# A change to a kernel

A Trainium2 kernel in raw Bass. Each change is traced through the code before it is run; then its result is given, and at the end why.

## The inputs

From the reference program:

~~~python
D_MODEL = 1024
BATCH = 1
SEQ = 256
DEPTH = 1
MEM_LEN = 256
D_MIX = D_MODEL
D_RWKV = D_MIX // 2
D_CONV = D_MIX - D_RWKV
RWKV_HEAD = 64
RWKV_HEADS = D_RWKV // RWKV_HEAD
CONV_WIDTH = 31
DECAY_LORA = 64
AAA_LORA = 64
MV_LORA = 32
GATE_LORA = 128
XA_HEADS = 4
XA_HEAD_DIM = D_MODEL // XA_HEADS
D_FF = -(-8 * D_MODEL // (3 * 256)) * 256
RMS_EPS = 1e-6
LN_EPS = 1e-5
GN_EPS = 64e-5
DECAY_SCALE = math.exp(-0.5)
N_RWKV_COLS = 3 * D_RWKV + DECAY_LORA + AAA_LORA + GATE_LORA
N_IN_FIRST = 2 * D_CONV + N_RWKV_COLS
N_IN_REST = N_IN_FIRST + MV_LORA
DEPTH_2 = 2
N_MIXERS = 2
N_A_LAYERS = (DEPTH_2 + N_MIXERS - 1) // N_MIXERS
N_B_LAYERS = DEPTH_2 // N_MIXERS
ATTN_HEAD_DIM = 128
ATTN_HEADS = D_MODEL // ATTN_HEAD_DIM
MOBA_BLOCK = 256
MOBA_TOPK = 3
Q_CHUNK = 128
ROPE_THETA = 10000.0
SSM_EXPAND = 2
SSM_D_INNER = SSM_EXPAND * D_MODEL
SSM_HEAD_DIM = 64
SSM_HEADS = SSM_D_INNER // SSM_HEAD_DIM
SSM_GROUPS = 8
SSM_HEADS_PER_GROUP = SSM_HEADS // SSM_GROUPS
def setup_inputs(seed=0):
    out = dict(first_inputs(seed))
    for name, value in second_inputs(seed + 1).items():
        if name != "x":
            out[name + "_2"] = value
    return out
def setup_inputs(seed=0):
    import zlib
    import numpy as np
    out = dict(_drawn_inputs(seed))
    spreads = {}
    factors = {'conv_ln_b': 3.551,
     'k_k': 7.281,
     'lnx_b': 4.956,
     'ffn1_norm_2': 3.38,
     'ffn2_norm_2': 3.835,
     'attn_q_norm_2': 8.0,
     'attn_k_norm_2': 8.0,
     'ssm_conv_b_2': 4.496,
     'ssm_norm_2': 8.103}
    for name, (base, spread) in spreads.items():
        noise = np.random.default_rng([zlib.crc32(name.encode()), seed]).standard_normal(out[name].shape)
        drawn = base * np.exp(spread * noise) if base else spread * noise
        out[name] = __import__('jax').numpy.asarray(drawn.astype(out[name].dtype))
    for name, factor in factors.items():
        out[name] = (out[name] * factor).astype(out[name].dtype)
    return out
~~~

## The kernel

This version passes the check below. Parts that the changes do not touch are left out, as marked.

~~~python
import math
from collections import namedtuple
from contextlib import ExitStack
import concourse.bass as bass
from concourse import mybir
F32 = mybir.dt.float32
F32R = mybir.dt.float32r
I32 = mybir.dt.int32
ALU = mybir.AluOpType
ACT = mybir.ActivationFunctionType
AX = mybir.AxisListType
P = 128
T = 256
TT = T // P
D = 1024
KC = D // P
FF = 2816
NB = FF // 256
HD = 64
CK = 64
NCK = T // CK
G = 8
R = 3
H = 4
LOOP = 12
# ... lines 26 to 32 stand in the diff
    FIRST[_name] = _n
    _n += _count
NSLOTS = _n
PCOLS = [("gain", 80), ("ssm_norm", 16), ("mu", 14), ("w0", 4), ("a0", 4), ("k_k", 4), ("k_a", 4), ("r_k", 4),
         ("lnx_g", 4), ("lnx_b", 4), ("conv_w", 124), ("conv_b", 4), ("ln_g", 4), ("ln_b", 4),
         ("sconv_w", 128), ("sconv_b", 32), ("wa_up", 512), ("g_up", 512), ("w_dt", 256)]
PROWS = [("q_gain", 128), ("k_gain", 128), ("dt_bias", 32), ("a_log", 32),
         ("d_skip", 32)]
CCOLS = [("ident", 128), ("pair", 128), ("ones", 128), ("upper", 128), ("future", 128),
         ("s_lt_t", 64), ("s_le_t", 64), ("eye64", 64), ("off1T", 64), ("off", 384), ("inv_freq", 64), ("zeros", 64)]
def offsets(table):
    at, out = 0, {}
    for name, width in table:
        out[name] = (at, width)
        at += width
    return out, at
PAT, NP_ = offsets(PCOLS)
RAT, NR_ = offsets(PROWS)
CAT, NC_ = offsets(CCOLS)
def build_program(nc, W, cols, rows, post_gains, consts, x_in, mem_in, pos_in, out):
    with ExitStack() as ctx:
# ... lines 54 to 60 left out
        h_hi = sb("h_hi", KC * T, F32R)[:].rearrange("p (c t) -> p c t", c=KC)
        h_lo = sb("h_lo", KC * T, F32R)[:].rearrange("p (c t) -> p c t", c=KC)
# ... lines 63 to 81 left out
        PS = ctx.enter_context(nc.psum_tensor("PS", [P, 8, 512], F32))
        def pc(name, i=0, n=1):
            at = PAT[name][0] + i
            return ptab[:, at:at + n]
        def row(name):
            at, w = RAT[name]
            return rtab[:, at:at + w]
        def cn(name, i=0, n=None):
            at, w = CAT[name]
            n = w if n is None else n
            return ctab[:, at + i:at + i + n]
        ident = cn("ident")
# ... lines 94 to 130 left out
        RU, U = v_f[:, 0:512], v_f[:, 512:1024]
# ... lines 132 to 153 left out
        xsT = xsT_r.rearrange("p (c t) -> p c t", c=16)
        y_s = xsT_r.rearrange("p (t d) -> p t d", t=TT)
        bcT = region(o, 4096).rearrange("p (c t) -> p c t", c=16); o += 4096
        xtok_r = region(o, 4096); o += 4096
        xtok = xtok_r.rearrange("p (t d) -> p t d", t=TT)
        z_r = region(o, 4096); o += 4096
        z_s = z_r.rearrange("p (t d) -> p t d", t=TT)
        Btok = region(o, 1024).rearrange("p (g n) -> p g n", g=G); o += 1024
# ... lines 162 to 168 left out
        junk = region(o, 256); o += 256
# ... lines 170 to 172 left out
        dta_r, dt_, dte, aexp = sm(64), sm(64), sm(64), sm(32)
        dta = dta_r.rearrange("p (t h) -> p t h", t=TT)
        nacs, dec0, eacs = sm(64), sm(32), sm(32)
        cvar, cstd, crstd, bst, bag = sm(2), sm(2), sm(2), sm(12), sm(4)
        ymean, ynvar, ynstd, ynrstd = sm(16), sm(16), sm(16), sm(16)
        ysms, ysstd, ysr = sm(16), sm(16), sm(16)
# ... lines 179 to 193 left out
        S = namedtuple("Signals", NAMES)(*[sem(n) for n in NAMES])
        loaded = [sem(f"loaded{r}") for r in range(R)]
        def done(eng, name, slot, i=0):
            eng.wait_ge(S.half_done, LOOP * i + 2 * (FIRST[name] + slot) + 2)
        def ffn_half(f, kind, b):
            at = {"G": 3 * b - 1 if b else 0, "U": 3 * b if b else 1, "D": 3 * b + 4 if b < NB - 1 else 32}[kind]
# ... lines 200 to 203 left out
        def _(pool):
# ... lines 205 to 247 left out
            pool.wait_ge(S.rows_loaded, 16)
            pool.wait_ge(S.sT_ready, 10)
# ... lines 250 to 252 left out
            def gate(n):
# ... lines 254 to 256 left out
                tt(y, y, z_s[:, t, g * 256:(g + 1) * 256], ALU.mult).then_inc(S.g_yev, 1)
# ... lines 258 to 295 left out
        def _(pe):
            mm = nc.tensor.matmul
            def norm(k, src=xn):
                pe.wait_ge(S.xn_ready, 4 * k + 2)
                for c in range(KC):
                    if c == 2:
                        pe.wait_ge(S.xn_ready, 4 * k + 4)
                    for t in range(TT):
                        at = c % 2 * 256 + t * P
# ... lines 305 to 311 left out
            def feat_half(n, bank, j, i=0, normed=None):
                pe.wait_ge(S.lo_ready, LOOP * i + n + 1)
                for c in range(KC):
                    if normed is not None and c % 2 == 0:
                        pe.wait_ge(S.hT_ready, 8 * normed + c + 2)
# ... lines 317 to 320 left out
            def feat_slot(n, bank, i=0, normed=None):
                feat_half(n, bank, 0, i, normed)
                feat_half(n + 1, bank, 1, i)
            def rows_half(n, hi, lo, bank, start, stop, i=0, last_of_x=False):
                pe.wait_ge(S.lo_ready, LOOP * i + n + 1)
                for t in range(TT):
                    ts = slice(t * P, (t + 1) * P)
# ... lines 328 to 334 left out
            def rows_matrix(name, bank, n=4, first=0, normed=None, last_of_x=False):
                for j in range(2 * n):
                    if normed is not None:
                        pe.wait_ge(S.hT_ready, 8 * normed + j + 1)
                    rows_half(2 * (FIRST[name] + first) + j, h_hi[:, j % KC, :], h_lo[:, j % KC, :], bank, j == 0,
                              j == 2 * n - 1, 0, last_of_x and j == 2 * n - 1)
# ... lines 341 to 362 left out
            def attention(a, src_q, src_k, src_v, dtiles, first, causal):
# ... lines 364 to 379 left out
                def transposed(h):
                    pe.wait_ge(S.prob_ready, 4 * a + h + 1)
                    for m in range(2):
                        for t in range(TT):
                            if causal and m > t:
                                continue
                            at = m * T + t * P
# ... lines 387 to 389 left out
                def output(h):
                    pe.wait_ge(S.probT_ready, 4 * a + h + 1)
                    for j in range(dtiles):
                        c = (first + h) * dtiles + j
                        o_ = h * dtiles + j
                        at = o_ % 2 * T
# ... lines 396 to 409 left out
            for n in range(11):
# ... lines 411 to 413 left out
                if n == 2:
                    pe.wait_ge(S.lora_ready, 3)
                    for q, rows_ in enumerate((slice(0, 64), slice(64, 128))):
                        for c in range(4):
                            at = PAT["wa_up"][0] + c * P
# ... lines 419 to 534 left out
            for c in range(4):
                for t in range(TT):
                    at = c % 2 * T + t * P
# ... lines 538 to 540 left out
            def mixed_rows(js):
                for j in js:
                    pe.wait_ge(S.yf_ready, [1, 1, 1, 1, 2, 2, 3, 3][j])
                    rows_half(2 * FIRST["w_out"] + j, h_hi[:, j, :], h_lo[:, j, :], 0, j == 0, j == 7, 0, j == 7)
            mixed_rows(range(4))
            pe.wait_ge(S.yn_ready, 2)
            for c in range(4):
                for t in range(TT):
                    at = c % 2 * T + t * P
                    last = nc.tensor.transpose(PS[:, 4 + c // 2, at:at + P], Y[:, t, c * P:(c + 1) * P], ident)
# ... lines 551 to 554 left out
            for n in range(4):
                if n == 0:
                    pe.wait_ge(S.hT_ready, 16)
                if n >= 2:
                    pe.wait_ge(S.kmT_ready, n - 1)
                feat_slot(2 * (FIRST["km"] + n), 4 + n % 2)
            pe.wait_ge(S.x_part, 4)
            rows_matrix("vm", 0)
# ... lines 563 to 565 left out
            for n in range(4):
                feat_slot(2 * (FIRST["wq"] + n), n, 0, None if n else 2)
# ... lines 568 to 570 left out
            rows_matrix("wo", 4, last_of_x=True)
# ... lines 572 to 576 left out
            rows_matrix("q", 0, normed=5)
            rows_matrix("k", 4)
            pe.wait_ge(S.qk_evac, 4)
            rows_matrix("v", 0)
            for q, src in enumerate((q_r, k_r)):
# ... lines 582 to 586 left out
                s3 = src.rearrange("p (t d) -> p t d", t=TT)
                for h in range(8):
                    for t in range(TT):
                        at = h % 2 * T + t * P
                        last = nc.tensor.transpose(PS[:, 4 + h // 2, at:at + P], s3[:, t, h * P:(h + 1) * P], ident)
                last.then_inc(S.qkT_done, 1)
            pe.wait_ge(S.qkT_ready, 8)
            pe.wait_ge(S.v_ready, 4)
            pe.wait_ge(S.rounded_ready, 1)
            attention(1, qT, kT2, v2, 1, 0, True)
            pe.wait_ge(S.o_ready, 6)
            attention(2, qT, kT2, v2, 1, 4, True)
            pe.wait_ge(S.o_ready, 8)
            rows_matrix("attn_o", 4, last_of_x=True)
            norm(6)
            ffn(2)
# ... lines 603 to 645 stand in the diff
                if n >= 2:
                    pe.wait_ge(S.g_lt, n - 1)
                    pe.wait_ge(S.g_w, n - 1)
                mm(PS[:, b, :], ident_r, future_r.unsqueeze(1).broadcast_to([P, 4, P]), start=True, stop=False)
                for r in range(4):
                    h = 4 * g + r
                    for part in (dta_hi, dta_lo):
                        mm(PS[:, b, r * P:(r + 1) * P], part[:, t, h:h + 1].broadcast_to([P, P]), upper_r,
                           start=False, stop=r == 3 and part is dta_lo)
                mm(PS[:, 2 + b, 0:P], bcT[:, g, t * P:(t + 1) * P], bcT[:, 8 + g, t * P:(t + 1) * P],
                   start=True, stop=True).then_inc(S.g_cb, 1)
            def back(n):
                g, t, b = n // 2, n % 2, n % 2
                if t == 0:
# ... lines 660 to 662 left out
                    mm(PS[:, 6, 0:256], Btok[:, g, :], xdec[:, g % 2, :], start=True, stop=True).then_inc(S.g_st, 1)
                else:
# ... lines 665 to 667 left out
                    mm(PS[:, 7, 0:256], bcT[:, 8 + g, P:T], stT[:, g % 2, :], start=True, stop=True)
# ... lines 669 to 672 left out
                for r in range(4):
                    last = mm(PS[:, 4 + b, r * 64:(r + 1) * 64], Wd[:, b, r, :], xdt[:, b, r * 64:(r + 1) * 64],
# ... lines 675 to 677 left out
            for n in range(2 * G):
                if n + 1 < 2 * G:
                    front(n + 1)
                back(n)
            def out_transposes(n):
                pe.wait_ge(S.ysn_ready, 2 * n + 2)
                for j in range(2):
                    for t in range(TT):
                        c = 2 * n + j
                        last = nc.tensor.transpose(PS[:, n % 4, j * T + t * P:j * T + (t + 1) * P],
                                                   y_s[:, t, c * P:(c + 1) * P], ident)
# ... lines 689 to 691 left out
            for n in range(8):
                pe.wait_ge(S.ysT_ready, 2 * n + 2)
                for j in range(2):
                    c = (2 * n + j) % KC
                    rows_half(2 * (FIRST["ssm_out"] + n) + j, h_hi[:, c, :], h_lo[:, c, :], 4, n == 0 and j == 0,
# ... lines 697 to 702 left out
        def _(act):
            A = nc.scalar.activation
            cursor = [0]
            def split(last, i=0):
                while cursor[0] <= min(last, 2 * NSLOTS - 1):
                    n = cursor[0]
                    if n % 2 == 0:
                        act.wait_ge(loaded[n // 2 % R], i * (16 * LOOP // 2 // R) + 16 * (n // 2 // R + 1))
                    if n >= H:
                        act.wait_ge(S.half_done, LOOP * i + n - H + 1)
                    A(w_hi[:, n % H, :], raw[:, n % (2 * R), :], ACT.Copy).then_inc(S.hi_ready, 1)
                    cursor[0] += 1
            def when_done(name, slot):
                split(2 * (FIRST[name] + slot) + 4)
                done(act, name, slot)
            def warm_sqrt():
                A(warm, warm, ACT.Sqrt)
            def stats(k, src=X, parts=0):
# ... lines 721 to 728 left out
                A(std, ms, ACT.Sqrt).then_inc(S.std_ready, 1)
# ... lines 730 to 737 left out
            def ysquare(k, bank, name, slot):
                for t in range(TT):
# ... lines 740 to 743 left out
                    for h in range(2):
                        A(xn[:, t, h * 512:(h + 1) * 512], PS[:, bank + 2 * t + h, :], ACT.Square,
                          accum_out=yssq[:, 2 * t + h:2 * t + h + 1]).then_inc(S.yssq_ready, 1)
                act.wait_ge(S.yms_ready, k + 1)
                A(ystd, yms, ACT.Sqrt).then_inc(S.ystd_ready, 1)
            def ffn(f):
                def silu(b, i=0, ii=0):
# ... lines 751 to 755 left out
                    A(sg[:, b % 2, :], PS[:, 4 + 2 * (b % 2), :], ACT.Silu).then_inc(S.silu_ready, 1)
# ... lines 757 to 770 left out
            def attention(a, scale, causal):
                def exps(h):
                    act.wait_ge(S.nmax_ready, 4 * a + h + 1)
                    for t in range(TT):
                        keys, s = (P if causal and t == 0 else T), 2 * h + t
                        last = A(prob[:, s, 0:keys], PS[:, h, t * T:t * T + keys], ACT.Exp, bias=nmax[:, s:s + 1],
                                 scale=scale, accum_out=psum_[:, s:s + 1])
# ... lines 778 to 790 left out
            act.dma_start(rtab[:], rows.broadcast_to([P, NR_])).then_inc(S.rows_loaded, 16)
# ... lines 792 to 801 left out
            for n in range(11):
# ... lines 803 to 808 left out
                elif n < 9:
                    A(glu[:, (n - 7) * 512:(n - 6) * 512], PS[:, n % 4, :], ACT.Copy).then_inc(S.pin_ready, 1)
# ... lines 811 to 816 left out
                if n == 2:
# ... lines 818 to 822 left out
                    for c in range(4):
                        A(decay[:, c * T:(c + 1) * T], PS[:, 4 + c // 2, c % 2 * T:(c % 2 + 1) * T], ACT.Sigmoid,
                          bias=pc("w0", c))
                    for c in range(4):
                        last = A(a_f[:, c * T:(c + 1) * T], PS[:, 6 + c // 2, c % 2 * T:(c % 2 + 1) * T], ACT.Sigmoid,
                                 bias=pc("a0", c))
                    last.then_inc(S.a_ready, 1)
                    act.wait_ge(S.a_ready, 1)
                    A(invP, decay, ACT.Exp, scale=DECAY).then_inc(S.decay_ready, 1)
                    act.wait_ge(S.decay_ready, 1)
                    A(decay, decay, ACT.Exp, scale=-DECAY).then_inc(S.decay_ready, 1)
                if n == 4:
                    act.wait_ge(S.g_done, 1)
                    A(g_f, PS[:, 6:8, :].rearrange("p a b -> p (a b)"), ACT.Copy).then_inc(S.g_ready, 1)
                if n == 5:
                    act.wait_ge(S.kkmax_ready, 1)
                    A(tmp, tmp, ACT.Sqrt).then_inc(S.kk_std, 1)
            split(25)
            act.wait_ge(S.tok_done, 1)
            for i, (bank, dst, t) in enumerate(((0, V_t, 0), (1, V_t, 1), (2, K_t, 0), (3, K_t, 1),
                                                (6, B_t, 0), (7, B_t, 1))):
                if i % 2 == 0:
                    A(dst[:, t, :], PS[:, bank, :], ACT.Copy).then_inc(S.tok_ready, 1)
            act.wait_ge(S.ang_ready, 1)
            A(trig, trig, ACT.Sin).then_inc(S.trig_ready, 1)
            for lv in range(5):
                for t in range(TT):
                    act.wait_ge(S.invq_done, 2 * lv + t + 1)
                    A(Qis[t], PS[:, 3 * t, :], ACT.Copy).then_inc(S.invq_ready, 1)
            for g in range(NCK):
                t, cp = g // 2, 64 * (g % 2)
                act.wait_ge(S.ru_done, g + 1)
                A(RU[cp:cp + 64, :], PS[cp:cp + 64, 0, :], ACT.Copy).then_inc(S.ru_ready, 1)
                act.wait_ge(S.u_done, g + 1)
                A(U[cp:cp + 64, :], PS[cp:cp + 64, 1, :], ACT.Copy).then_inc(S.u_ready, 1)
                act.wait_ge(S.yc_done, g + 1)
                A(Y[cp:cp + 64, t, :], PS[cp:cp + 64, 2, :], ACT.Copy).then_inc(S.yc_ready, 1)
            act.wait_ge(S.cvar_ready, 1)
            A(cstd, cvar, ACT.Sqrt).then_inc(S.cstd_ready, 1)
            act.wait_ge(S.cnT_done, 1)
            for c in range(4):
                A(YF[:, c, :], PS[:, 6 + c // 2, c % 2 * T:(c % 2 + 1) * T], ACT.Silu, bias=pc("ln_b", c),
                  scale=pc("ln_g", c)).then_inc(S.convY_ready, 1)
            act.wait_ge(S.convY_ready, 4)
            A(h_hi[:, 0:4, :], YF[:, 0:4, :], ACT.Copy).then_inc(S.yf_hi, 1)
            act.wait_ge(S.ynvar_ready, 1)
            A(ynstd, ynvar, ACT.Sqrt).then_inc(S.ynstd_ready, 1)
            split(2 * FIRST["w_out"] + 5)
            for n in range(2):
                cs = slice(4 + 2 * n, 6 + 2 * n)
                act.wait_ge(S.yT_ready, n + 1)
                A(h_hi[:, cs, :], YF[:, cs, :], ACT.Copy).then_inc(S.yf_hi, 1)
# ... lines 875 to 878 left out
            warm_sqrt()
            split(2 * (FIRST["w_out"] + 3) + 4)
            to_h(1)
            ysquare(0, 0, "w_out", 3)
            for n in range(4):
                when_done("km", n)
                A(kmT[:, 2 * n:2 * n + 2, :], PS[:, 4 + n % 2, :].rearrange("p (c t) -> p c t", c=2), ACT.Copy)\
# ... lines 886 to 888 left out
            when_done("vm", 3)
            for b in range(4):
                A(vm[:, b // 2, b % 2 * 512:(b % 2 + 1) * 512], PS[:, b, :], ACT.Copy).then_inc(S.vm_ready, 1)
            to_h(2)
            for n in range(4):
                when_done("wq", n)
                A(qT[:, 2 * n:2 * n + 2, :], PS[:, n, :].rearrange("p (c t) -> p c t", c=2), ACT.Copy)\
                    .then_inc(S.qT_ready, 1)
            attention(0, 1.0 / 16, False)
            def outputs(a, first, banks):
                for n in range(banks):
                    act.wait_ge(S.o_done, [0, 4, 6][a] + n + 1)
                    A(h_hi[:, first + 2 * n:first + 2 * n + 2, :], PS[:, n, :].rearrange("p (c t) -> p c t", c=2),
                      ACT.Copy).then_inc(S.o_hi, 1)
            outputs(0, 0, 4)
            warm_sqrt()
            split(2 * (FIRST["wo"] + 3) + 4)
# ... lines 906 to 912 left out
            for q, (dst, bank) in enumerate(((q_r, 0), (k_r, 4))):
                when_done("qk"[q], 3)
                for b in range(4):
                    A(dst[:, b * 512:(b + 1) * 512], PS[:, bank + b, :], ACT.Copy).then_inc(S.qk_evac, 1)
                act.wait_ge(S.qk_evac, 4 * (q + 1))
                A(rt1, dst, ACT.Square).then_inc(S.qk_sq, 1)
                act.wait_ge(S.qk_ms, q + 1)
                A(qkstd[:, q * 16:(q + 1) * 16], qkms[:, q * 16:(q + 1) * 16], ACT.Sqrt).then_inc(S.qk_std, 1)
            when_done("v", 3)
            for b in range(4):
                A(v2[:, b // 2, b % 2 * 512:(b % 2 + 1) * 512], PS[:, b, :], ACT.Copy).then_inc(S.v_ready, 1)
            split(2 * FIRST["attn_o"] + 3)
            for q, dst in enumerate((qT, kT2)):
                act.wait_ge(S.qkT_done, q + 1)
                for n in range(4):
                    A(dst[:, 2 * n:2 * n + 2, :], PS[:, 4 + n, :].rearrange("p (c t) -> p c t", c=2), ACT.Copy)\
                        .then_inc(S.qkT_ready, 1)
            for half in range(2):
                attention(1 + half, 128 ** -0.5, True)
                outputs(1 + half, 4 * half, 2)
            warm_sqrt()
            split(2 * FIRST["attn_o"] + 11)
            norm(6)
            ffn(2)
# ... lines 937 to 953 stand in the diff
                A(dst, ctmp[:, c // 2 % 4, c % 2 * T:(c % 2 + 1) * T], ACT.Silu).then_inc(S.xbc_ready, 1)
            for n in range(16):
                when_done("xbc", n)
                if n >= 4:
                    act.wait_ge(S.xbc_ready, 2 * n - 6)
                for j in range(2):
# ... lines 960 to 986 stand in the diff
                act.wait_ge(S.g_cb, n + 1)
                if n >= 2:
                    act.wait_ge(S.g_w, n - 1)
                for r in range(4):
                    h = 4 * g + r
                    last = A(LT[:, b, r, :], PS[:, b, r * P:(r + 1) * P], ACT.Exp,
                             bias=nacs[:, t * 32 + h:t * 32 + h + 1])
                last.then_inc(S.g_lt, 1)
                if t == 0:
                    act.wait_ge(S.g_st, g + 1)
                    if g >= 2:
                        act.wait_ge(S.g_y, n - 2)
# ... lines 999 to 1011 stand in the diff
                    act.wait_ge(S.half_done, 2 * FIRST["ssm_out"] + c - KC + 1)
                A(h_hi[:, c % KC, :], PS[:, c // 2 % 4, c % 2 * T:(c % 2 + 1) * T], ACT.Copy,
                  scale=pc("ssm_norm", c)).then_inc(S.ysT_hi, 1)
            warm_sqrt()
            split(2 * FIRST["ssm_out"] + 18)
            norm(9)
            ffn(4)
        @block.vector
        def _(dve):
            v = nc.vector
            steps = [0]
            def step(ins):
                steps[0] += 1
                ins.then_inc(S.dve_step, 1)
                dve.wait_ge(S.dve_step, steps[0])
            cursor = [0]
            def split(last, i=0):
                while cursor[0] <= min(last, 2 * NSLOTS - 1):
                    n = cursor[0]
                    dve.wait_ge(S.hi_ready, LOOP * i + n + 1)
                    v.tensor_tensor(w_lo[:, n % H, :], raw[:, n % (2 * R), :], w_hi[:, n % H, :].bitcast(F32),
                                    ALU.subtract).then_inc(S.lo_ready, 1)
                    cursor[0] += 1
            def when_done(name, slot):
                split(2 * (FIRST[name] + slot) + 4)
                done(dve, name, slot)
            def stats(k, src=X, dst=xn):
                dve.wait_ge(S.ssq_ready, 4 * (k + 1))
                step(v.tensor_tensor(ms, ssq[:, 0:4:2], ssq[:, 1:4:2], ALU.add))
                v.tensor_scalar(ms, ms, 1.0 / D, 1e-6, ALU.mult, ALU.add).then_inc(S.ms_ready, 1)
                dve.wait_ge(S.std_ready, k + 1)
                step(v.reciprocal(rstd, std))
                for hs in (slice(0, 256), slice(256, 1024)):
                    for t in range(TT):
                        v.tensor_scalar(dst[:, t, hs], src[:, t, hs], rstd[:, t:t + 1], None, ALU.mult)\
                            .then_inc(S.xn_ready, 1)
            def to_h(k):
                for c in range(KC):
                    dve.wait_ge(S.hT_hi, 8 * k + c // 2 * 2 + 2)
                    v.scalar_tensor_tensor(h_lo[:, c, :], PS[:, 4 + c // 2, c % 2 * T:(c % 2 + 1) * T],
                                           pc("gain", 8 * k + c), h_hi[:, c, :].bitcast(F32), ALU.mult, ALU.subtract)\
                        .then_inc(S.hT_ready, 1)
            def norm(k, after=None):
                stats(k)
                if after:
                    split(2 * (FIRST[after[0]] + after[1]) + 4)
                to_h(k)
            def ynorm(k, bank):
                dve.wait_ge(S.yssq_ready, 4 * (k + 1))
                step(v.tensor_tensor(yms, yssq[:, 0:4:2], yssq[:, 1:4:2], ALU.add))
                v.tensor_scalar(yms, yms, 1.0 / D, 1e-6, ALU.mult, ALU.add).then_inc(S.yms_ready, 1)
                dve.wait_ge(S.ystd_ready, k + 1)
                step(v.reciprocal(yrstd, ystd))
                dve.wait_ge(S.gain_loaded, 16 * (k + 1))
                parts = [(t, slice(h * 512, (h + 1) * 512), bank + 2 * t + h) for t in range(TT) for h in range(2)]
# ... lines 1067 to 1070 left out
                for n, (t, hs, b) in enumerate(parts):
# ... lines 1072 to 1075 left out
                    v.tensor_tensor(X[:, t, hs], X[:, t, hs], xn[:, t, hs], ALU.add).then_inc(S.x_part, 1)
                    dve.wait_ge(S.x_part, 4 * k + n + 1)
            residuals = [0]
            def residual(bank, factor, name, slot):
# ... lines 1080 to 1084 left out
                for t in range(TT):
                    if t:
                        done(dve, name, slot)
                    for h in range(2):
                        hs = slice(h * 512, (h + 1) * 512)
                        v.scalar_tensor_tensor(X[:, t, hs], PS[:, bank + 2 * t + h, :], factor, X[:, t, hs],
                                               ALU.mult, ALU.add).then_inc(S.x_part, 1)
# ... lines 1092 to 1154 left out
            v.tensor_copy(upper_r, cn("upper")).then_inc(S.rounded_ready, 1)
# ... lines 1156 to 1196 left out
            v.scalar_tensor_tensor(invP, newton, 2.0, invP, ALU.add, ALU.mult).then_inc(S.invP_ready, 1)
# ... lines 1198 to 1215 left out
            for i, (bank, dst, t) in enumerate(((0, V_t, 0), (1, V_t, 1), (2, K_t, 0), (3, K_t, 1),
                                                (6, B_t, 0), (7, B_t, 1))):
                if i % 2 == 1:
                    v.tensor_copy(dst[:, t, :], PS[:, bank, :]).then_inc(S.tok_ready, 1)
# ... lines 1220 to 1257 left out
            for t in range(TT):
# ... lines 1259 to 1267 left out
                v.tensor_tensor(heads(RBT), grams(6, 0), m24(cn("s_le_t")), ALU.mult).then_inc(S.gram_ready, 1)
# ... lines 1269 to 1272 left out
                v.tensor_tensor(h8(Loff), h8(NL), b8(cn("off", 64, 64)), ALU.mult).then_inc(S.inv_ready, 1)
# ... lines 1274 to 1297 left out
            def head_stats(t):
                ts, sq = slice(8 * t, 8 * t + 8), sqr[:, t * 512:(t + 1) * 512].rearrange("p (h d) -> p h d", h=8)
# ... lines 1300 to 1313 left out
            v.tensor_scalar(cvar, bag[:, 1:4:2], 1e-5, None, ALU.add).then_inc(S.cvar_ready, 1)
# ... lines 1315 to 1325 left out
            v.tensor_scalar(ynvar, ynvar, 1.0 / 64, 64e-5, ALU.mult, ALU.add).then_inc(S.ynvar_ready, 1)
# ... lines 1327 to 1352 left out
            when_done("wq", 3)
            def outputs(a, first, banks):
                for n in range(banks):
                    dve.wait_ge(S.o_hi, [0, 4, 6][a] + n + 1)
                    cs = slice(first + 2 * n, first + 2 * n + 2)
                    v.tensor_tensor(h_lo[:, cs, :], PS[:, n, :].rearrange("p (c t) -> p c t", c=2),
                                    h_hi[:, cs, :].bitcast(F32), ALU.subtract).then_inc(S.o_ready, 1)
            attention(0, 1.0 / 16, False)
            outputs(0, 0, 4)
            when_done("wo", 3)
# ... lines 1363 to 1365 left out
            when_done("ffn0", 32)
# ... lines 1367 to 1370 left out
            dve.wait_ge(S.rows_loaded, 16)
            norm(5, ("ffn1", 32))
            hd = lambda ap: ap.rearrange("p (s d) -> p s d", s=16)
            for q in range(2):
                when_done("qk"[q], 3)
                dve.wait_ge(S.qk_sq, q + 1)
                qs = slice(q * 16, (q + 1) * 16)
                step(v.tensor_reduce(qkms[:, qs], hd(rt1), AX.X, ALU.add))
                v.tensor_scalar(qkms[:, qs], qkms[:, qs], 1.0 / 128, 1e-6, ALU.mult, ALU.add).then_inc(S.qk_ms, 1)
            for q, (src, gain) in enumerate(((q_r, "q_gain"), (k_r, "k_gain"))):
                split(2 * FIRST["v"] + 3 + q)
                dve.wait_ge(S.qk_std, q + 1)
                qs = slice(q * 16, (q + 1) * 16)
                step(v.reciprocal(qkr[:, qs], qkstd[:, qs]))
                step(v.tensor_tensor(hd(src), hd(src), qkr[:, qs].unsqueeze(2).broadcast_to([P, 16, 128]), ALU.mult))
                v.tensor_tensor(hd(src), hd(src), row(gain).unsqueeze(1).broadcast_to([P, 16, 128]), ALU.mult)\
                    .then_inc(S.qk_normed, 1)
                dve.wait_ge(S.qk_normed, q + 1)
                s4 = src.rearrange("p (t h d) -> p t h d", t=TT, h=8)
                w1 = rt1.rearrange("p (t h d) -> p t h d", t=TT, h=8)
                for t in range(TT):
                    cos = tr[:, 1, t, :].unsqueeze(1).broadcast_to([P, 8, 64])
                    split(cursor[0] if cursor[0] < 2 * FIRST["attn_o"] + 4 else 0)
# ... lines 1394 to 1398 left out
                v.tensor_tensor(hs_(src, 0), hs_(rt1, 0), hs_(rt2, 0), ALU.subtract)
                v.tensor_tensor(hs_(src, 64), hs_(rt1, 64), hs_(rt2, 64), ALU.add).then_inc(S.qk_roped, 1)
            split(2 * FIRST["attn_o"] + 3)
            attention(1, 128 ** -0.5, True)
            outputs(1, 0, 2)
            attention(2, 128 ** -0.5, True)
            outputs(2, 4, 2)
            residual(4, 1.0, "attn_o", 3)
            norm(6, ("attn_o", 3))
            ffn(2)
            residual(0, 0.5, "ffn2", 32)
            norm(7, ("ffn2", 32))
# ... lines 1411 to 1433 stand in the diff
                ps = PS[:, 4 + c // 2 % 4, c % 2 * T:(c % 2 + 1) * T]
                dst = ctmp[:, c // 2 % 4, c % 2 * T:(c % 2 + 1) * T]
                for back in (1, 2):
                    step(v.scalar_tensor_tensor(dst[:, back:T], ps[:, 0:T - back], pc("sconv_w", (3 - back) * 32 + c),
                                                dst[:, back:T], ALU.mult, ALU.add))
                v.scalar_tensor_tensor(dst[:, 3:T], ps[:, 0:T - 3], pc("sconv_w", c), dst[:, 3:T], ALU.mult,
                                       ALU.add).then_inc(S.conv4_ready, 1)
            dve.wait_ge(S.dta_ready, 1)
# ... lines 1442 to 1447 stand in the diff
            b4 = lambda ap: ap.unsqueeze(2).broadcast_to([P, 4, 64])
            def finish(n):
                g, t, b = n // 2, n % 2, n % 2
                gs = slice(g * 256, (g + 1) * 256)
                y = y_s[:, t, gs]
                dve.wait_ge(S.g_y, n + 1)
                dve.wait_ge(S.g_dx, n + 1)
                last = v.tensor_tensor(y, dx[:, b, :], PS[:, 4 + b, 0:256], ALU.add)
                if t:
                    step(last)
# ... lines 1458 to 1463 stand in the diff
                    dve.wait_ge(S.g_y, n - 1)
                dve.wait_ge(S.g_lt, n + 1)
                v.tensor_tensor(Wd[:, b, :, :], LT[:, b, :, :], PS[:, 2 + b, 0:P].unsqueeze(1).broadcast_to([P, 4, P]),
# ... lines 1467 to 1483 stand in the diff
                v.scalar_tensor_tensor(h_lo[:, c % KC, :], PS[:, c // 2 % 4, c % 2 * T:(c % 2 + 1) * T],
                                       pc("ssm_norm", c), h_hi[:, c % KC, :].bitcast(F32), ALU.mult, ALU.subtract)\
                    .then_inc(S.ysT_ready, 1)
            residual(4, 1.0, "ssm_out", 7)
            norm(9, ("ssm_out", 7))
            ffn(4)
            residual(0, 0.5, "ffn4", 32)
def constants():
    import numpy as np
    c = np.zeros((P, NC_), np.float32)
    def put(name, value):
        at, width = CAT[name]
        c[:, at:at + width] = np.asarray(value, np.float32).reshape(P, width)
    i, j = np.arange(P)[:, None], np.arange(P)[None, :]
    s, t = i % CK, np.arange(CK)[None, :]
    put("ident", i == j)
    put("pair", i // HD == j // HD)
    put("ones", np.ones((P, P)))
    put("upper", i <= j)
    put("future", np.where(j < i, -1e30, 0.0))
# ... lines 1504 to 1509 left out
    put("off", np.stack([off(s, t, 2 ** lv) for lv in range(6)], 1))
    put("inv_freq", np.broadcast_to(np.float32(10000.0) ** (-np.arange(64, dtype=np.float32) / np.float32(64)), (P, 64)))
    return c
def kernel(**inputs):
    import numpy as np
    import concourse.bacc as bacc
    from concourse.bass_utils import run_bass_kernel_spmd
    a = {name: np.asarray(value) for name, value in inputs.items()}
    def feat(w):
        n = w.shape[1] // 256
        return w.reshape(KC, P, n, 2, P).transpose(2, 1, 3, 0, 4).reshape(n, P, 2048)
    def rows(w):
        n = w.shape[0] // 256
        return w.reshape(n, 2, P, 1024).transpose(0, 2, 1, 3).reshape(n, P, 2048)
    def ffn(gate, up, down):
        g, u, d = feat(gate), feat(up), rows(down)
        order = [g[0], u[0]]
        for b in range(1, NB):
            order += [g[b], u[b], d[b - 1]]
        return np.stack(order + [d[NB - 1]])
    wi = a["w_in_first"]
    w_in = np.concatenate([wi[:, D + 1536:], wi[:, D + 512:D + 1024], wi[:, D:D + 512], wi[:, D + 1024:D + 1536],
                           wi[:, :D]], 1)
    wkv, gu, qkv, win2 = a["wkv"][0], a["w_gu"][0], a["attn_w_qkv_2"][0], a["ssm_w_in_2"][0]
    def ffn2(which, i):
        return ffn(a[f"ffn{which}_w_gate_2"][i], a[f"ffn{which}_w_up_2"][i], a[f"ffn{which}_w_down_2"][i])
    parts = {"w_in": feat(w_in), "km": feat(wkv[:, :D]), "vm": rows(wkv[:, D:]), "w_out": rows(a["w_out"][0]),
# ... lines 1537 to 1544 stand in the diff
        return w.reshape(-1, P).T
    g = a["norm_gains"][0]
    f1, mx, f2 = a["ffn1_norm_2"], a["mix_norm_2"], a["ffn2_norm_2"]
    gains = [g[0], a["mem_norm_g"], g[2], g[4], f1[0], mx[0], f2[0], f1[1], mx[1], f2[1]]
    wa = np.concatenate([a["w_up"][0], a["a_up"][0]], 0)
    wdt = win2[:, 6144:].reshape(KC, P, 32).transpose(1, 0, 2).reshape(P, 256)
    values = {"gain": col(np.concatenate(gains)), "ssm_norm": col(a["ssm_norm_2"][0]), "mu": col(a["mu_first"]),
              "w0": col(a["w0"][0]), "a0": col(a["a0"][0]), "k_k": col(a["k_k"][0]), "k_a": col(a["k_a"][0]),
              "r_k": col(a["r_k"][0].reshape(-1)), "lnx_g": col(a["lnx_g"][0]), "lnx_b": col(a["lnx_b"][0]),
              "conv_w": col(a["conv_w"][0].reshape(-1)), "conv_b": col(a["conv_b"][0]), "ln_g": col(a["conv_ln_g"][0]),
              "ln_b": col(a["conv_ln_b"][0]), "sconv_w": col(a["ssm_conv_w_2"][0].reshape(-1)),
              "sconv_b": col(a["ssm_conv_b_2"][0]), "wa_up": wa, "g_up": a["g_up"][0], "w_dt": wdt}
    cols = np.ascontiguousarray(np.concatenate([values[n] for n, _ in PCOLS], 1))
    rvals = {"q_gain": a["attn_q_norm_2"][0], "k_gain": a["attn_k_norm_2"][0],
             "dt_bias": a["ssm_dt_bias_2"][0], "a_log": a["ssm_a_log_2"][0], "d_skip": a["ssm_d_2"][0]}
    rws = np.concatenate([rvals[n] for n, _ in PROWS])[None, :]
    arrays = {"W": W, "cols": cols, "rows": rws, "post_gains": np.ascontiguousarray(g[1::2]), "consts": constants(),
              "x": np.ascontiguousarray(a["x"][0]),
              "mem": np.ascontiguousarray(a["mem"][0]),
              "pos": np.ascontiguousarray(a["positions_2"][0].reshape(TT, P).T.astype(np.int32))}
# ... lines 1565 to 1570 left out
~~~

## The check

Each version is built for the chip and then run in the instruction-level simulator with its race detector on. The run must end, and the outputs must be finite and agree with the reference within bounds. A version can fail by a data race, a semaphore race, a deadlock, NaN or inf, wrong values, a read of memory that it has not written, or a refusal by the build. The simulator fills memory that was never written with NaN and refuses most reads of bytes that still belong to an earlier tile.

## Change 1, to the kernel above

~~~diff
--- before.py
+++ after.py
@@ -26,7 +26,7 @@
 DECAY = math.exp(-0.5)
 STREAM = [("w_in", 11), ("w_out", 4), ("km", 4), ("vm", 4), ("wq", 4), ("wo", 4), ("ffn0", 33), ("ffn1", 33),
           ("q", 4), ("k", 4), ("v", 4), ("attn_o", 4), ("ffn2", 33), ("ffn3", 33),
-          ("z", 8), ("xbc", 16), ("ssm_out", 8), ("ffn4", 33)]
+          ("xbc", 16), ("z", 8), ("ssm_out", 8), ("ffn4", 33)]
 FIRST = {}
 _n = 0
 for _name, _count in STREAM:
@@ -603,43 +603,46 @@
             norm(7)
             ffn(3)
             norm(8)
-            pe.wait_ge(S.hT_ready, 72)
-            for t in range(TT):
-                for c in range(KC):
-                    ts = slice(t * P, (t + 1) * P)
-                    mm(PS[:, 4 + t, 0:32], h_hi[:, c, ts].bitcast(F32), pc("w_dt", c * 32, 32), start=c == 0, stop=False)
-                    last = mm(PS[:, 4 + t, 0:32], h_lo[:, c, ts].bitcast(F32), pc("w_dt", c * 32, 32), start=False,
-                              stop=c == KC - 1)
-            last.then_inc(S.dt_done, 1)
-            for half in range(2):
-                if half:
-                    pe.wait_ge(S.z_ready2, 4)
-                rows_matrix("z", 0, first=4 * half)
-            pe.wait_ge(S.dta_ready, 1)
-            for t in range(TT):
-                mm(PS[:, 6, t * 32:(t + 1) * 32], cn("upper"), dta[:, t, :], start=True, stop=True)
-            mm(PS[:, 6, 64:96], cn("ones"), dta[:, 0, :], start=True, stop=True).then_inc(S.acs_done, 1)
-            pe.wait_ge(S.acs_ready, 1)
             for n in range(16):
                 bank = [4, 5, 6, 7][n % 4]
                 if n >= 4:
                     pe.wait_ge(S.conv4_ready, 2 * (n - 3))
-                feat_slot(2 * (FIRST["xbc"] + n), bank)
+                feat_slot(2 * (FIRST["xbc"] + n), bank, 0, None if n else 8)
+                if n == 0:
+                    for t in range(TT):
+                        for c in range(KC):
+                            ts = slice(t * P, (t + 1) * P)
+                            mm(PS[:, t, 0:32], h_hi[:, c, ts].bitcast(F32), pc("w_dt", c * 32, 32), start=c == 0,
+                               stop=False)
+                            last = mm(PS[:, t, 0:32], h_lo[:, c, ts].bitcast(F32), pc("w_dt", c * 32, 32), start=False,
+                                      stop=c == KC - 1)
+                    last.then_inc(S.dt_done, 1)
+                if n == 5:
+                    pe.wait_ge(S.dta_ready, 1)
+                    for t in range(TT):
+                        mm(PS[:, 2, t * 32:(t + 1) * 32], cn("upper"), dta[:, t, :], start=True, stop=True)
+                    mm(PS[:, 2, 64:96], cn("ones"), dta[:, 0, :], start=True, stop=True).then_inc(S.acs_done, 1)
+            def to_tokens(ns):
+                for n in ns:
+                    if n < 4:
+                        pe.wait_ge(S.xbc_ready, 32)
+                    else:
+                        pe.wait_ge(S.sT_ready, n - 3)
+                    for q in range(4):
+                        if n < 8:
+                            src = xsT[:, n % 4 * 4 + q, n // 4 * P:(n // 4 + 1) * P]
+                        else:
+                            src = bcT[:, (n - 8) * 4 + q, 0:P]
+                        last = nc.tensor.transpose(PS[:, 4 + n % 4, q * P:(q + 1) * P], src, ident)
+                    last.then_inc(S.sT_done, 1)
+            pe.wait_ge(S.acs_ready, 1)
+            rows_matrix("z", 0)
+            to_tokens(range(4))
+            pe.wait_ge(S.z_ready2, 4)
+            rows_matrix("z", 0, first=4)
+            to_tokens(range(4, 10))
             pe.wait_ge(S.z_ready2, 8)
-            for n in range(10):
-                if n < 4:
-                    pe.wait_ge(S.xbc_ready, 32)
-                else:
-                    pe.wait_ge(S.sT_ready, n - 3)
-                for q in range(4):
-                    if n < 8:
-                        src = xsT[:, n % 4 * 4 + q, n // 4 * P:(n // 4 + 1) * P]
-                    else:
-                        src = bcT[:, (n - 8) * 4 + q, 0:P]
-                    last = nc.tensor.transpose(PS[:, n % 4, q * P:(q + 1) * P], src, ident)
-                last.then_inc(S.sT_done, 1)
             pe.wait_ge(S.sT_ready, 10)
-            pe.wait_ge(S.conv4_ready, 32)
             pe.wait_ge(S.dsplit_hi, 2)
             def front(n):
                 g, t, b = n // 2, n % 2, n % 2
@@ -937,17 +940,6 @@
             norm(7)
             ffn(3)
             norm(8)
-            act.wait_ge(S.dt_abs, 1)
-            A(dte, dte, ACT.Exp, scale=-1.0).then_inc(S.dt_exp, 1)
-            act.wait_ge(S.rows_loaded, 16)
-            A(aexp, row("a_log"), ACT.Exp).then_inc(S.aneg, 1)
-            act.wait_ge(S.dt_exp, 1)
-            A(dte, dte, ACT.Ln, bias=1.0).then_inc(S.dt_ln, 1)
-            for half in range(2):
-                when_done("z", 4 * half + 3)
-                for b in range(4):
-                    at = half * 1024 + b % 2 * 512
-                    A(z_s[:, b // 2, at:at + 512], PS[:, b, :], ACT.Silu).then_inc(S.z_ready2, 1)
             def conv_silu(c):
                 act.wait_ge(S.conv4_ready, c + 1)
                 dst = (xsT if c < 16 else bcT)[:, c % 16, :]
@@ -960,27 +952,44 @@
                     c = 2 * n + j
                     A(ctmp[:, n % 4, j * T:(j + 1) * T], PS[:, 4 + n % 4, j * T:(j + 1) * T], ACT.Identity,
                       bias=pc("sconv_b", c), scale=pc("sconv_w", 3 * 32 + c)).then_inc(S.conv1_ready, 1)
+                if n == 1:
+                    act.wait_ge(S.dt_abs, 1)
+                    A(dte, dte, ACT.Exp, scale=-1.0).then_inc(S.dt_exp, 1)
+                    act.wait_ge(S.rows_loaded, 16)
+                    A(aexp, row("a_log"), ACT.Exp).then_inc(S.aneg, 1)
+                    act.wait_ge(S.dt_exp, 1)
+                    A(dte, dte, ACT.Ln, bias=1.0).then_inc(S.dt_ln, 1)
                 if n:
                     conv_silu(2 * n - 2)
                     conv_silu(2 * n - 1)
             conv_silu(30)
             conv_silu(31)
+            def z_gate(half):
+                when_done("z", 4 * half + 3)
+                for b in range(4):
+                    at = half * 1024 + b % 2 * 512
+                    A(z_s[:, b // 2, at:at + 512], PS[:, b, :], ACT.Silu).then_inc(S.z_ready2, 1)
+            def tokens_in(ns):
+                for n in ns:
+                    act.wait_ge(S.sT_done, n + 1)
+                    if n < 8:
+                        dst = xtok[:, n // 4, n % 4 * 512:(n % 4 + 1) * 512]
+                    else:
+                        dst = Btok[:, (n - 8) * 4:(n - 7) * 4, :].rearrange("p g n -> p (g n)")
+                    A(dst, PS[:, 4 + n % 4, :], ACT.Copy).then_inc(S.sT_ready, 1)
+            z_gate(0)
+            tokens_in(range(4))
+            z_gate(1)
+            tokens_in(range(4, 10))
             act.wait_ge(S.acs_ready, 1)
             A(dec0, dec0, ACT.Exp).then_inc(S.decay2_done, 1)
             A(eacs, nacs[:, 32:64], ACT.Exp, scale=-1.0).then_inc(S.decay2_done, 1)
-            for n in range(10):
-                act.wait_ge(S.sT_done, n + 1)
-                if n < 8:
-                    dst = xtok[:, n // 4, n % 4 * 512:(n % 4 + 1) * 512]
-                else:
-                    dst = Btok[:, (n - 8) * 4:(n - 7) * 4, :].rearrange("p g n -> p (g n)")
-                A(dst, PS[:, n % 4, :], ACT.Copy).then_inc(S.sT_ready, 1)
             def gated_square(n):
                 g, t = n // 2, n % 2
                 act.wait_ge(S.g_yev, n + 1)
                 if n >= 1:
                     act.wait_ge(S.ys_sq, n)
-                A(junk, y_s[:, t, g * 256:(g + 1) * 256], ACT.Square, accum_out=ysms[:, t * G + g:t * G + g + 1])\
+                A(junk, y_s[:, t, g * 256:(g + 1) * 256], ACT.Square, accum_out=ysms[:, n:n + 1])\
                     .then_inc(S.ys_sq, 1)
             for n in range(2 * G):
                 g, t, b = n // 2, n % 2, n % 2
@@ -999,13 +1008,16 @@
                     A(stT[:, g % 2, :], PS[:, 6, 0:256], ACT.Copy).then_inc(S.g_stready, 1)
                 if n >= 3:
                     gated_square(n - 3)
-            warm_sqrt()
+                if n == G + 3:
+                    act.wait_ge(S.ys_ms, 1)
+                    A(ysstd[:, 0:G], ysms[:, 0:G], ACT.Sqrt).then_inc(S.ys_std, 1)
             for n in range(2 * G - 3, 2 * G):
                 gated_square(n)
-            act.wait_ge(S.ys_ms, 1)
-            A(ysstd, ysms, ACT.Sqrt).then_inc(S.ys_std, 1)
             split(2 * FIRST["ssm_out"] + 3)
             for c in range(16):
+                if c == KC:
+                    act.wait_ge(S.ys_ms, 2)
+                    A(ysstd[:, G:2 * G], ysms[:, G:2 * G], ACT.Sqrt).then_inc(S.ys_std, 1)
                 act.wait_ge(S.ysT_done, c // 2 + 1)
                 if c >= KC:
                     split(2 * FIRST["ssm_out"] + c - KC + 4)
@@ -1411,23 +1423,26 @@
             ffn(3)
             residual(0, 0.5, "ffn3", 32)
             norm(8, ("ffn3", 32))
-            dve.wait_ge(S.dt_done, 1)
-            for t in range(TT):
-                last = v.tensor_tensor(dt_[:, t * 32:(t + 1) * 32], PS[:, 4 + t, 0:32], row("dt_bias"), ALU.add)
-            step(last)
-            step(v.tensor_scalar(dte, dt_, -1.0, None, ALU.mult))
-            v.tensor_tensor(dte, dte, dt_, ALU.max).then_inc(S.dt_abs, 1)
-            dve.wait_ge(S.dt_ln, 1)
-            step(v.scalar_tensor_tensor(dt_, dt_, 0.0, dte, ALU.max, ALU.add))
-            dve.wait_ge(S.aneg, 1)
-            for t in range(TT):
-                last = v.scalar_tensor_tensor(dta[:, t, :], dt_[:, t * 32:(t + 1) * 32], -1.0, aexp, ALU.mult, ALU.mult)
-            last.then_inc(S.dta_ready, 1)
-            when_done("z", 7)
-            dve.wait_ge(S.acs_done, 1)
-            step(v.tensor_scalar(nacs, PS[:, 6, 0:64], -1.0, None, ALU.mult))
-            v.tensor_tensor(dec0, nacs[:, 0:32], PS[:, 6, 64:96], ALU.add).then_inc(S.acs_ready, 1)
             for c in range(32):
+                if c == 2:
+                    dve.wait_ge(S.dt_done, 1)
+                    for t in range(TT):
+                        last = v.tensor_tensor(dt_[:, t * 32:(t + 1) * 32], PS[:, t, 0:32], row("dt_bias"), ALU.add)
+                    step(last)
+                    step(v.tensor_scalar(dte, dt_, -1.0, None, ALU.mult))
+                    v.tensor_tensor(dte, dte, dt_, ALU.max).then_inc(S.dt_abs, 1)
+                if c == 6:
+                    dve.wait_ge(S.dt_ln, 1)
+                    step(v.scalar_tensor_tensor(dt_, dt_, 0.0, dte, ALU.max, ALU.add))
+                    dve.wait_ge(S.aneg, 1)
+                    for t in range(TT):
+                        last = v.scalar_tensor_tensor(dta[:, t, :], dt_[:, t * 32:(t + 1) * 32], -1.0, aexp, ALU.mult,
+                                                      ALU.mult)
+                    last.then_inc(S.dta_ready, 1)
+                if c == 14:
+                    dve.wait_ge(S.acs_done, 1)
+                    step(v.tensor_scalar(nacs, PS[:, 2, 0:64], -1.0, None, ALU.mult))
+                    v.tensor_tensor(dec0, nacs[:, 0:32], PS[:, 2, 64:96], ALU.add).then_inc(S.acs_ready, 1)
                 if c % 2 == 0:
                     when_done("xbc", c // 2)
                 dve.wait_ge(S.conv1_ready, c // 2 * 2 + 2)
@@ -1442,6 +1457,7 @@
             v.tensor_copy(dta_hi, dta).then_inc(S.dsplit_hi, 1)
             dve.wait_ge(S.dsplit_hi, 1)
             v.tensor_tensor(dta_lo, dta, dta_hi.bitcast(F32), ALU.subtract).then_inc(S.dsplit_hi, 1)
+            split(2 * (FIRST["z"] + 8) - 1)
             dve.wait_ge(S.sT_ready, 10)
             dve.wait_ge(S.decay2_done, 2)
             r4 = lambda ap: ap.rearrange("p (r d) -> p r d", r=4)
@@ -1458,6 +1474,16 @@
                     step(v.tensor_tensor(r4(dx[:, b, :]), r4(PS[:, 7, 0:256]), b4(eacs[:, 4 * g:4 * g + 4]), ALU.mult))
                     last = v.tensor_tensor(y, y, dx[:, b, :], ALU.add)
                 last.then_inc(S.g_sum, 1)
+            def group_means(half):
+                dve.wait_ge(S.ys_sq, G * (half + 1))
+                ms_ = ysms[:, G * half:G * (half + 1)]
+                v.tensor_scalar(ms_, ms_, 1.0 / 256, 1e-6, ALU.mult, ALU.add).then_inc(S.ys_ms, 1)
+            def group_scales(half):
+                dve.wait_ge(S.ys_std, half + 1)
+                step(v.reciprocal(ysr[:, G * half:G * (half + 1)], ysstd[:, G * half:G * (half + 1)]))
+                for n in range(G * half, G * (half + 1)):
+                    y = y_s[:, n % 2, n // 2 * 256:(n // 2 + 1) * 256]
+                    v.tensor_scalar(y, y, ysr[:, n:n + 1], None, ALU.mult).then_inc(S.ysn_ready, 1)
             for n in range(2 * G):
                 b = n % 2
                 if n >= 2:
@@ -1467,17 +1493,16 @@
                                 ALU.mult).then_inc(S.g_w, 1)
                 if n >= 1:
                     finish(n - 1)
+                if n == G + 3:
+                    group_means(0)
+                if n == G + 4:
+                    group_scales(0)
             finish(2 * G - 1)
-            dve.wait_ge(S.ys_sq, 2 * G)
-            v.tensor_scalar(ysms, ysms, 1.0 / 256, 1e-6, ALU.mult, ALU.add).then_inc(S.ys_ms, 1)
-            dve.wait_ge(S.ys_std, 1)
-            step(v.reciprocal(ysr, ysstd))
-            for g in range(G):
-                for t in range(TT):
-                    y = y_s[:, t, g * 256:(g + 1) * 256]
-                    v.tensor_scalar(y, y, ysr[:, t * G + g:t * G + g + 1], None, ALU.mult).then_inc(S.ysn_ready, 1)
             split(2 * FIRST["ssm_out"] + 3)
             for c in range(16):
+                if c == KC:
+                    group_means(1)
+                    group_scales(1)
                 if c >= KC:
                     split(2 * FIRST["ssm_out"] + c - KC + 4)
                 dve.wait_ge(S.ysT_hi, c // 2 * 2 + 2)
@@ -1537,8 +1562,8 @@
              "wq": feat(a["wq"][0]), "wo": rows(a["wo"][0]), "ffn0": ffn(gu[:, :FF], gu[:, FF:], a["w_down"][0]),
              "ffn1": ffn2(1, 0), "q": rows(qkv[:, :D]), "k": rows(qkv[:, D:2 * D]), "v": rows(qkv[:, 2 * D:]),
              "attn_o": rows(a["attn_w_o_2"][0]), "ffn2": ffn2(2, 0), "ffn3": ffn2(1, 1),
-             "z": np.concatenate([rows(win2[:, :1024]), rows(win2[:, 1024:2048])]),
-             "xbc": feat(win2[:, 2048:6144]), "ssm_out": rows(a["ssm_w_out_2"][0]), "ffn4": ffn2(2, 1)}
+             "xbc": feat(win2[:, 2048:6144]),
+             "z": np.concatenate([rows(win2[:, :1024]), rows(win2[:, 1024:2048])]), "ssm_out": rows(a["ssm_w_out_2"][0]), "ffn4": ffn2(2, 1)}
     W = np.concatenate([parts[name] for name, _ in STREAM])
     assert W.shape == (NSLOTS, P, 2048)
     def col(w):
~~~

### Trace

1. Hunks in diff order.
- STREAM: "xbc" (16 slots) now precedes "z" (8); FIRST changes for both.
- PE: xbc first into banks 4..7; dt matmuls after slot 0 into banks 0,1; acs matmuls after slot 5 into bank 2; z in banks 0..3; token transposes moved to banks 4..7, split 4 + 6 around z's second half. The `conv4_ready, 32` wait is removed.
- ACT: softplus pieces at n == 1; `z_gate`, `tokens_in` after the convolution; `ysms` column becomes n; two half-width Sqrts; one `warm_sqrt` removed.
- DVE: dt, dta, acs pieces at c == 2, 6, 14; an extra `split`; `group_means`/`group_scales` in halves.
- Host: `parts` reordered.

2. Host layout. W is concatenated by `for name, _ in STREAM`, so the dict's own order is irrelevant. 4096/256 = 16 feat slots for xbc; z gives 4 + 4 row slots. Sizes agree with STREAM.

3. First xbc slot. Norm 8 leaves transposes in banks 4..7, and `feat_slot(..., None if n else 8)` writes bank 4. Can this overwrite a bank still being read? With normed = 8, c = 0 waits hT_ready 66. DVE's to_h has then finished c = 0 and 1, which are both halves of bank 4, each after hT_hi 66. Bank 4 is free, while DVE goes on in bank 5. At c = 6 the wait is 72, so slot 1's bank 5 and the dt reads of all h chunks are covered by the first half.

4. dt. Banks 0,1 were last read by `residual(0, 0.5, "ffn3", 32)`, whose X feeds norm 8; hT_ready 72 comes after that. Each bank holds one group, start at c = 0, stop at the last h_lo. DVE at c == 2 waits dt_done and reads `PS[:, t, 0:32]`, then `step(last)`. No PE write touches banks 0,1 again until z, which waits acs_ready 1; that increment follows the dt reads on DVE. Closed.

5. Could the early softplus deadlock? ACT n = 0 gives conv1_ready 2; DVE does c = 0,1, then dt at c = 2 before its own slot-1 wait. ACT at n = 1 does slot 1's Identity and waits dt_abs 1. DVE's block needs only dt_done, incremented by PE after slot 0. Its `dt_abs` releases ACT, which gives dt_exp, aneg and dt_ln, then conv_silu(0), (1). DVE at c = 6 needs dt_ln and aneg, both from n = 1. PE after slot 5 waits dta_ready. Slot 5 waits conv4_ready 4; DVE reaches c = 6 after c = 5, which needs only slot 2. Weight halves for slot 5 are 2F+10 and 2F+11 (F = FIRST xbc); DVE at c = 8 splits through 2F+12, and that needs slot 4, which precedes slot 5 on PE. DVE at c = 14 needs acs_done, after slot 5. No cycle.

6. acs in bank 2. Three one-shot groups on disjoint columns, each start and stop. A later start clears bits, but by the Trainium skill's PSUM page it clears bits and not data, and none of the three accumulates further. DVE reads columns 0:64, then 64:96, then acs_ready. z into banks 0..3 waits for it. Closed by `pe.wait_ge(S.acs_ready, 1)`.

7. Weight split across z. Let Z = FIRST z. At slot 15, ACT and DVE have split to 2Z+2. z's first half needs 2Z+7. DVE leaves its c loop after xbc, runs the dta split and then `split(2 * (FIRST["z"] + 8) - 1)`, covering 2Z+15. ACT's `when_done("z", 3)` covers 2Z+10 and `when_done("z", 7)` covers 2Z+18, where the last half waits half_done 2Z+15. That is reachable: PE has lo halves through 2Z+15. DVE waits sT_ready 10 only after its split. Without that split PE would starve; with it, it does not.

8. Token transposes and z interleaved. PE: z half 0, transposes 0..3 (xbc_ready 32), wait z_ready2 4, z half 1, transposes 4..9, wait z_ready2 8 and sT_ready 10. ACT: z_gate(0) gives 4, tokens 0..3, z_gate(1) gives 8, tokens 4..9. The orders match. Banks 4..7: xbc_ready 32 follows conv_silu(31), which waits conv4_ready 32, so all DVE and ACT reads are past; the removed conv4 wait is thereby implied. Transpose 4 waits sT_ready 1 for bank 4, transpose 9 waits 6 for bank 5. z half 1 writes banks 0..3 while ACT reads 4..7: no shared bank.

9. Consumers. Pool's gate reads z_s after sT_ready 10; tokens 4..9 follow z_gate(1) on ACT, so that count still implies z. y_s overlays xsT; DVE's first finish follows sT_ready 10, after all transposes read xsT. `dec0` and `eacs` exps follow acs_ready, and DVE waits decay2_done 2. front(0) writes banks 0 and 2 after z_ready2 8.

10. h buffers. z is now the last reader before ACT writes h_hi in the ssm_out stage. ACT has waited z slot 7's half_done in z_gate(1); xbc and dt precede it on PE. h_lo is written by DVE after ysT_hi. Closed.

11. Half-way group norm. gated_square(n) writes column n; group_scales scales `y_s[:, n % 2, n // 2 ...]` by ysr column n, the same (g, t). At DVE n = 11, after finish(10), group_means(0) waits ys_sq 8, from gated_square(7) at ACT n = 10. ACT at n = 11 issues LT(11) before waiting ys_ms 1, so DVE's Wd(11) has g_lt 12; finish(10) needs back(10), whose LT and Wd exist. DVE n = 12: Wd(12) needs g_lt 13, which ACT gives after its Sqrt; finish(11) needs g_stready 6 at most, from ACT n = 10; then ys_std 1 is present. No cycle. ACT may write ysms columns 8 upward meanwhile: disjoint bytes. y_s groups 0..3 were gated by Pool and squared before ys_sq 8.

12. New early release: ysn_ready 2 now arrives at DVE n = 12, not after the whole loop. Does out_transposes(0) hit bank 0 too soon? PE issues it after back(15), whose matmuls read Wd(15); the exact wait stands in left-out lines 669 to 672. Wd(15) follows LT(15), the last read of banks 0,1, and is itself the last read of banks 2,3. A wait on g_w 16 clears all four. ssm_out's banks 4..7 wait ysT_ready, which DVE raises only after finish(15); bank 6's last ACT copy precedes ysT_hi.

13. Second half. ACT and DVE both finish c = 0..7 from ysT_done 1..4. DVE at c = 8 waits ys_sq 16, raises ys_ms 2; ACT at c = 8 waits that, raises ys_std 2; DVE scales to ysn_ready 16. out_transposes(4) needs 10. PE's first ssm_out halves need lo 0..3, split before the loop. ACT waits ysT_done 5 only after its Sqrt. Closed, with the calls in left-out lines 697 to 702 not shown.

14. Weighing. No fault was met. The riskiest new access is the transpose into bank 0 after the early ysn_ready, closed by back(15)'s need of Wd(15); next is the starvation of z, closed by the added split. The forecast is a pass, with small doubt for left-out waits and region aliases.

Verdict before the run: it passes the check (chance of passing: 86 in 100).

### Result

The version passed the check.

## Why change 1 passed

A near version deadlocked:

~~~text
DeadlockException: Deadlock detected!
simulate(): machine quiescent with 26 timeline(s) still parked — deadlock:
  core 0 I-10196: parked on SemWait { wait: SyncWait { sync_type: semaphore, id: 237, ant_name: Some("ys_ms"), wait_mode: sem_ge_imm, wait_value: Some(2), wait_reg: None }, receive_overhead_ns: 8 }
  core 0 I-12559: parked on SemWait { wait: SyncWait { sync_type: semaphore, id: 110, ant_name: Some("ysT_hi"), wait_mode: sem_ge_imm, wait_value: Some(2), wait_reg: None }, receive_overhead_ns: 7 }
[cut]
~~~

From that version to this one:

~~~diff
--- before.py
+++ after.py
@@ -1012,10 +1012,11 @@
                     act.wait_ge(S.ys_ms, 1)
                     A(ysstd[:, 0:G], ysms[:, 0:G], ACT.Sqrt).then_inc(S.ys_std, 1)
-            split(2 * FIRST["ssm_out"] + 3)
             for n in range(2 * G - 3, 2 * G):
                 gated_square(n)
-            act.wait_ge(S.ys_ms, 2)
-            A(ysstd[:, G:2 * G], ysms[:, G:2 * G], ACT.Sqrt).then_inc(S.ys_std, 1)
+            split(2 * FIRST["ssm_out"] + 3)
             for c in range(16):
+                if c == KC:
+                    act.wait_ge(S.ys_ms, 2)
+                    A(ysstd[:, G:2 * G], ysms[:, G:2 * G], ACT.Sqrt).then_inc(S.ys_std, 1)
                 act.wait_ge(S.ysT_done, c // 2 + 1)
                 if c >= KC:
~~~

The place most easily broken is the second half of the group norm, split between ACT and DVE around `c == KC`. DVE writes `group_means(1)`, the only second increment of `ys_ms`, inside its `for c in range(16)` loop. Before that it must pass `dve.wait_ge(S.ysT_hi, c // 2 * 2 + 2)` for c = 0 to 7, and `ysT_hi` is incremented only by ACT's copies into `h_hi` in ACT's own loop.

In the near version ACT executed `act.wait_ge(S.ys_ms, 2)` before that loop. ACT then waited for DVE's second `ys_ms`, while DVE at c = 0 waited for `ysT_hi` 2. The message counts 26 parked timelines, and the two printed here are these waits: I-10196 on `ys_ms` >= 2 and I-12559 on `ysT_hi` >= 2. They are likely the ACT and DVE instructions named here; the message does not print the engines.

This version puts ACT's wait under `if c == KC:`. ACT's first eight copies need only `ysT_done` 1 to 4, which come from transposes fed by `group_scales(0)`. They raise `ysT_hi` to 8, so DVE completes c = 7, reaches c = 8 and issues `group_means(1)`. The deciding rule comes from the code: an engine's stream runs in order, so a wait must not precede the increments that its own setter depends on.

On a chip. No chip run of this version is shown, and a pass in the simulator leaves that open.

The trace in hindsight. The forecast was right, and step 13 decided it: both engines finish c = 0..7 from `ysT_done` 1..4, then DVE raises `ys_ms` to 2 and ACT passes at c = 8. That is the cycle which the near version closed and this one does not.

Step 12 leaned on left-out lines for back(15)'s wait, and steps 12 and 13 on the unprinted calls of `out_transposes`; the pass settles both for the simulator. The final step called the bank 0 transpose the riskiest access, while the near run shows that the placement of the `ys_ms` wait was the tighter spot.

To carry over. When a reduction shared by two engines is split into halves and one half moves inside a loop, check that each engine's wait for the other sits after the loop trips whose increments the other needs to get there.
